# A change to a kernel

A Trainium2 kernel in raw Bass. Each change is traced through the code before it is run; then its result is given, and at the end why.

## The inputs

From the reference program:

~~~python
D_MODEL = 1024
BATCH = 1
SEQ = 512
DEPTH = 2
DEC_BATCH = 8
DEC_SEQ = 4
PAST_LEN = 2048
PAGE_SIZE = 128
N_META = 16
BLOCK = 128
META_PAD = BLOCK - N_META
CHUNK_A = 128
CHUNK_C = 64
H_A = 4
DK_A = 128
DV_A = 128
H_B = 8
DH_B = 64
H_C = 4
DK_C = 128
DV_C = 256
GATE_RANK = 16
GATE_TAU = 16.0
SB_BIAS_INIT = -6.5
D_FF = 4 * D_MODEL
N_EVEN = (DEPTH + 1) // 2
N_ODD = DEPTH // 2
MIX_EVEN = H_A * DV_A + H_B * DH_B
MIX_ODD = H_C * DV_C
EVEN_SPLITS = (H_A * DK_A, H_A * DK_A, H_A * DV_A, H_A * DV_A, H_A, H_A, H_B * DH_B, H_B * DH_B, H_B * DH_B)
ODD_SPLITS = (H_C * DK_C, H_C * DK_C, H_C * DV_C, H_C * DV_C, GATE_RANK)
EVEN_IN = sum(EVEN_SPLITS)
ODD_IN = sum(ODD_SPLITS)
EPS = 1e-6
kernel_name = "hybrid_mlstm_stickbreak_gla_decode_step"
f32 = jnp.float32
_drawn_inputs = setup_inputs
def setup_inputs(seed: int = 0) -> dict:
    key = jax.random.key(seed)
    ks = jax.random.split(key, 24)
    n_pages = PAST_LEN // PAGE_SIZE
    n_pool = (DEC_BATCH * n_pages * 5) // 4
    nrm = jax.random.normal
    page_table = jax.random.permutation(ks[8], n_pool)[:DEC_BATCH * n_pages].reshape(DEC_BATCH, n_pages).astype(jnp.int32)
    b_gate_even = jnp.concatenate([0.1 * nrm(ks[12], (N_EVEN, H_A)), 3.0 + 0.1 * nrm(ks[13], (N_EVEN, H_A))], axis=-1)
    return {
        "x_prompt": nrm(ks[0], (BATCH, SEQ, D_MODEL), f32),
        "x_sample": nrm(ks[1], (DEC_BATCH, DEC_SEQ, D_MODEL), f32),
        "cache_sb_k": nrm(ks[2], (N_EVEN, n_pool, PAGE_SIZE, H_B, DH_B), f32),
        "cache_sb_v": nrm(ks[3], (N_EVEN, n_pool, PAGE_SIZE, H_B, DH_B), f32),
        "state_mlstm_c": nrm(ks[4], (N_EVEN, DEC_BATCH, H_A, DK_A, DV_A), f32),
        "state_mlstm_n": nrm(ks[5], (N_EVEN, DEC_BATCH, H_A, DK_A), f32),
        "state_mlstm_m": nrm(ks[6], (N_EVEN, DEC_BATCH, H_A), f32),
        "state_gla_s": 0.1 * nrm(ks[7], (N_ODD, DEC_BATCH, H_C, DK_C, DV_C), f32),
        "page_table": page_table,
        "meta_tokens": nrm(ks[9], (N_META, D_MODEL), f32),
        "norm_gains": 1.0 + 0.02 * nrm(ks[10], (DEPTH, 4, D_MODEL), f32),
        "w_in_even": nrm(ks[11], (N_EVEN, D_MODEL, EVEN_IN), f32) * D_MODEL ** -0.5,
        "b_gate_even": b_gate_even,
        "b_sb_even": SB_BIAS_INIT + 0.3 * nrm(ks[23], (N_EVEN, H_B), f32),
        "g_head_even": 1.0 + 0.02 * nrm(ks[14], (N_EVEN, H_A * DV_A), f32),
        "w_out_even": nrm(ks[15], (N_EVEN, MIX_EVEN, D_MODEL), f32) * MIX_EVEN ** -0.5,
        "w_in_odd": nrm(ks[16], (N_ODD, D_MODEL, ODD_IN), f32) * D_MODEL ** -0.5,
        "w_gate_up_odd": nrm(ks[17], (N_ODD, GATE_RANK, H_C * DK_C), f32) * GATE_RANK ** -0.5,
        "b_gate_up_odd": 0.1 * nrm(ks[18], (N_ODD, H_C * DK_C), f32),
        "g_head_odd": 1.0 + 0.02 * nrm(ks[19], (N_ODD, H_C * DV_C), f32),
        "w_out_odd": nrm(ks[20], (N_ODD, MIX_ODD, D_MODEL), f32) * MIX_ODD ** -0.5,
        "w_up": nrm(ks[21], (DEPTH, D_MODEL, D_FF), f32) * D_MODEL ** -0.5,
        "w_down": nrm(ks[22], (DEPTH, D_FF, D_MODEL), f32) * D_FF ** -0.5,
    }
def setup_inputs(seed=0):
    import zlib
    import numpy as np
    out = dict(_drawn_inputs(seed))
    spreads = {}
    factors = {}
    for name, (base, spread) in spreads.items():
        noise = np.random.default_rng([zlib.crc32(name.encode()), seed]).standard_normal(out[name].shape)
        drawn = base * np.exp(spread * noise) if base else spread * noise
        out[name] = __import__('jax').numpy.asarray(drawn.astype(out[name].dtype))
    for name, factor in factors.items():
        out[name] = (out[name] * factor).astype(out[name].dtype)
    return out
~~~

## The kernel

This version passes the check below. Parts that the changes do not touch are left out, as marked.

~~~python
from contextlib import ExitStack
import numpy as np
import concourse.bass as bass
from concourse import mybir
D = 1024
P = 128
KB = D // P
SEQ, N_META, DEC_B, DEC_T = 512, 16, 8, 4
N_SAMP = DEC_B * DEC_T
N_TOK = SEQ + N_SAMP + N_META
HALF = N_TOK // 2
N_TILE = SEQ // P
SAMP0, META0 = SEQ, SEQ + N_SAMP
T4 = N_SAMP + N_META
H_A, H_B, H_C = 4, 8, 4
DH_B = 64
DV_C = 256
N_PAGES = 16
D_FF = 4 * D
EPS = 1e-6
N_EVEN_BLK = 28
QA, KA, VA, OA, QB, KBB, VB = range(0, 28, 4)
N_ODD_BLK = 24
QC, KC, VC, RC = 0, 4, 8, 16
SLAB_TILES = 16
SLAB = SLAB_TILES * P
MLP_GROUPS = D_FF // 512
S_EVEN, S_OUT, S_MLP, S_ODD = 14, 4, 4 * MLP_GROUPS, 12
# ... lines 29 to 67 left out
class Own:
    def __init__(self, eng, sem):
        self.eng, self.sem, self.n, self.loop, self.per = eng, sem, 0, 0, 0
    def link(self, ins):
        self.n += 1
        ins.then_inc(self.sem, 1)
        self.eng.wait_ge(self.sem, self.loop + self.n)
    def start(self, i, per):
        self.loop, self.per, self.n0 = i * per, per, self.n
    def end(self, trips):
        assert self.n - self.n0 == self.per, f"steps per iteration: {self.n - self.n0}"
        self.n, self.loop = self.n0 + trips * self.per, 0
def build(nc, x, weights, w_gate, w_gdn, w_gup, k_cache, v_cache, pages, c_in, gla_in, m_in, gains, g_even, g_odd,
# ... lines 81 to 85 left out
    with ctx:
        sbuf0 = (nc.sbuf_base + 63) // 64 * 64
        def at(name, off, shape, dt=f32):
            return nc.alloc_sbuf_tensor_at(name, shape, dt, offset=sbuf0 + off)
        def sem(name):
            return ctx.enter_context(nc.semaphore(name))
        ROW = N_TOK * 4
        o_hT = 0
        o_M = o_hT + KB * ROW
        o_xn = o_M + 24 * ROW
        o_raw = o_xn + KB * ROW
        o_hi = o_raw + 2 * SLAB * 4
        o_lo = o_hi + 2 * SLAB * 4
# ... lines 99 to 110 left out
        pj = at("pj", o_pj, [P, N_EVEN_BLK, N_TOK])
# ... lines 112 to 120 left out
        bsr = at("bsr", o_s + 384, [P, 32])
# ... lines 122 to 125 left out
        ptab = at("ptab", o_s + 640, [1, P], i32)
# ... lines 127 to 130 left out
        ones = cst[:, C_ONE:C_ONE + P]
        after = cst[:, C_U:C_U + P]
        strict = cst[:, C_SBM:C_SBM + P]
        ps = ctx.enter_context(nc.psum_tensor("ps", [P, 8, 512], f32))
# ... lines 135 to 139 left out
        ext = at("ext", o, [H_A, 3, DEC_B, 5]); o += 512
# ... lines 141 to 155 left out
        hx = at("hx", o, [P, 5, P + 1]); o += 2624
        hn = at("hn", o, [P, 5, P]); o += 2560
        kwm = at("kwm", o, [N_SAMP, DEC_B, P]); o += 4096
        so = at("so", o_s + 1184, [P, N_TOK])
# ... lines 160 to 180 stand in the diff
        z = at("z", o, [P, WA]); o += 4 * WA
        lz = at("lz", o, [P, WA]); o += 4 * WA
        sp = at("sp", o, [P, WA]); o += 4 * WA
        qz = at("qz", o, [P, 2, N_TOK]); o += 2 * ROW
        assert o <= o_pj + 16 * ROW
        o = o_xn
# ... lines 187 to 192 stand in the diff
        own = None
# ... lines 194 to 200 stand in the diff
        def expv(act, out, in_, **k):
            return act.activation(out, in_, ACT.Exp, **k)
        RAW = [sem("raw0"), sem("raw1")]
        CREDIT = 16
        def load_pairs(sp_, first, last):
            with sp_.Fori(first // 2, last // 2) as i:
                for par in range(2):
                    sp_.wait_ge(S["lo"], i * 2 + (par + 1))
                    sp_.dma_start(raw[:, par], weights[bass.ds(i * 2 + par, 1), :, :, :]
# ... lines 210 to 213 left out
        def split_lo(dve, half_s, par):
            dve.wait_ge(S["hi"], half_s * 2 + (par + 1))
            dve.tensor_tensor(wlo[:, par], raw[:, par], whi[:, par].bitcast(f32), ALU.subtract).then_inc(S["lo"], 1)
        def product(pe, out, par, t, hi, lo, first, last):
            pe.matmul(out, whi[:, par, t, :], hi, start=first, stop=False)
            pe.matmul(out, whi[:, par, t, :], lo, start=False, stop=False)
            return pe.matmul(out, wlo[:, par, t, :], hi, start=False, stop=last)
        NS = {"even": S_EVEN, "out0": S_OUT, "odd": S_ODD, "out1": S_OUT}
        PJ0 = {"even": 0, "out0": S_EVEN, "odd": S_EVEN + S_OUT, "out1": S_EVEN + S_OUT + S_ODD}
        COLS = [slice(0, HALF), slice(HALF, N_TOK)]
        def proj_pe(pe, name):
            s0, n0 = SLAB0[name], PJ0[name]
            with pe.Fori(0, NS[name] // 2) as i:
                for par in range(2):
                    pe.wait_ge(S["lo"], i * 2 + (s0 + par + 3))
                    for f in range(2):
                        for h in range(2):
                            bank = 4 * par + 2 * f + h
                            pe.wait_ge(S[("pj_act", "pj_dve")[h]], i * 4 + (2 * n0 + 2 * par + f + 1 + CREDIT - 4))
# ... lines 233 to 235 left out
                            mm.then_inc(S["pj_done"], 1)
        def proj_act(act, name):
            s0, n0 = SLAB0[name], PJ0[name]
            with act.Fori(0, NS[name] // 2) as i:
                for par in range(2):
                    act.wait_ge(S["pj_done"], i * 8 + (4 * (n0 + par) + CREDIT))
                    split_hi(act, i + (s0 + par + 1) // 2, 1 - par)
                    for f in range(2):
                        act.wait_ge(S["pj_done"], i * 8 + (4 * (n0 + par) + 2 * f + 1 + CREDIT))
                        act.activation(pj[:, bass.ds(i * 4 + (2 * par + f), 1), COLS[0]], ps[:, 4 * par + 2 * f, 0:HALF],
                                       ACT.Copy).then_inc(S["pj_act"], 1)
        def proj_dve(dve, name):
            s0, n0 = SLAB0[name], PJ0[name]
            with dve.Fori(0, NS[name] // 2) as i:
                for par in range(2):
                    split_lo(dve, i + (s0 + par + 1) // 2, 1 - par)
                    for f in range(2):
                        dve.wait_ge(S["pj_done"], i * 8 + (4 * (n0 + par) + 2 * f + 2 + CREDIT))
                        dve.tensor_copy(pj[:, bass.ds(i * 4 + (2 * par + f), 1), COLS[1]],
                                        ps[:, 4 * par + 2 * f + 1, 0:HALF]).then_inc(S["pj_dve"], 1)
        def pj_all(eng, name):
            n = 2 * (PJ0[name] + NS[name]) + CREDIT
            eng.wait_ge(S["pj_act"], n)
            eng.wait_ge(S["pj_dve"], n)
        def mlp_pe(pe, L):
            s0, d0, u0 = SLAB0[f"mlp{L}"], 128 * L + CREDIT, 64 * L
            with pe.Fori(0, MLP_GROUPS) as g:
                for par in range(2):
                    pe.wait_ge(S["lo"], g * 4 + (s0 + par + 3))
                    for f in range(2):
                        for h in range(2):
                            j = 4 * par + 2 * f + h
                            pe.wait_ge(S["d_dve"], g * 16 + (d0 - 8 + j + 1))
# ... lines 269 to 272 left out
                for par in range(2):
                    pe.wait_ge(S["lo"], g * 4 + (s0 + par + 5))
                    for h in range(2):
                        if par == 0:
                            pe.wait_ge(S["u_lo"], g * 8 + (u0 + 9 + h))
                        for d in range(4):
# ... lines 279 to 281 left out
                            else:
                                pe.wait_ge(S["d_dve"], g * 16 + (d0 + j + 1))
# ... lines 284 to 287 left out
        def mlp_act(act, L):
            s0, d0, u0 = SLAB0[f"mlp{L}"], 128 * L + CREDIT, 64 * L
            def group(g, last=False):
                for par in range(2):
# ... lines 292 to 296 left out
                    for f in range(2):
                        for h in range(2):
                            j = 4 * par + 2 * f + h
                            act.wait_ge(S["up_done"], g * 8 + (u0 + j + 1))
                            act.wait_ge(S["u_lo"], g * 8 + (u0 + j + 1))
# ... lines 302 to 335 left out
                            dve.tensor_tensor(y, ps[:, 4 * h + d, 0:HALF], y, ALU.add).then_inc(S["d_dve"], 1)
# ... lines 337 to 363 left out
        def prenorm_dve(dve, n, L, g, q):
            for h in range(2):
                dve.wait_ge(S["n_rs"], 2 * n + h + 1)
                for k in range(KB):
                    ins = dve.scalar_tensor_tensor(xn[:, k, COLS[h]], hT[:, k, COLS[h]], gn[:, L, g, k:k + 1],
# ... lines 369 to 376 left out
        def postnorm_dve(dve, n, L, g):
            for h in range(2):
                dve.wait_ge(S["n_rs"], 2 * n + h + 1)
                for k in range(KB):
                    ins = dve.scalar_tensor_tensor(xn[:, k, COLS[h]], pj[:, k, COLS[h]], gn[:, L, g, k:k + 1],
# ... lines 382 to 543 left out
        def mlstm_act(act):
            with act.Fori(0, H_A) as i:
                act.wait_ge(S["m_cp"], i + 1)
                act.activation(so[:, :], pj[:, bass.ds(i + OA, 1), :].rearrange("p a n -> p (a n)"), ACT.Exp, scale=-1.0).then_inc(S["m_a"], 1)
# ... lines 548 to 550 left out
                act.activation(so[:, :], so[:, :], ACT.Exp, scale=-1.0).then_inc(S["m_so"], 1)
# ... lines 552 to 557 left out
                for c in range(5):
                    ins = act.activation(sT[:, 0:P], hn[:, c, :], ACT.Square, accum_out=ssq[:, c:c + 1])
                    ins.then_inc(S["m_sq"], 1)
# ... lines 561 to 563 left out
                act.activation(rs5[:, :], rs5[:, :], ACT.Exp, scale=-0.5).then_inc(S["m_rs"], 1)
# ... lines 565 to 613 left out
        def new_pe(pe):
# ... lines 615 to 621 left out
            pe.matmul(ps[0:N_SAMP, 5, 0:256], after[0:N_SAMP, 0:N_SAMP], spn[:, :], start=True, stop=True).then_inc(S["d_A"], 1)
# ... lines 623 to 626 left out
        def softplus_act(act, src, dst, s, k0):
            act.activation(dst, src, ACT.Abs).then_inc(s, 1)
            act.wait_ge(s, k0 + 1)
            act.activation(dst, dst, ACT.Exp, scale=-1.0).then_inc(s, 1)
            act.wait_ge(s, k0 + 2)
            n = dst.shape[0]
            return act.activation(dst, dst, ACT.Ln, bias=one[0:n, 0:1])
        def new_act(act):
            act.wait_ge(S["d_zs"], 1)
            softplus_act(act, zn[:, :], ln_[:, :], S["a_x"], 0).then_inc(S["d_l"], 1)
            act.wait_ge(S["d_t"], 1)
            act.activation(zn[:, :], zn[:, :], ACT.Exp).then_inc(S["d_e"], 1)
        def new_dve(dve):
            own.link(dve.memset(qbd[:, :, :, :], 0.0))
            for r, c in ((0, 0), (64, 4)):
                ins = dve.tensor_copy(qbd[r:r + 64, :, :, c:c + 4],
# ... lines 643 to 645 left out
            ins.then_inc(S["d_q"], 1)
# ... lines 647 to 650 left out
            v4 = lambda a: a.rearrange("p (s h t) -> p s h t", h=2, t=DEC_T)
            for p in range(4):
                ins = dve.scalar_tensor_tensor(v3(col(zn, p)), v3(ps[0:N_SAMP, 5, 64 * p:64 * p + 64]), DH_B ** -0.5,
                                               bsr[0:N_SAMP, 8 * p:8 * p + 8].rearrange("p (o c) -> p o c", o=1)
                                               .to_broadcast([N_SAMP, DEC_B, 8]), ALU.mult, ALU.add)
            ins.then_inc(S["d_zs"], 1)
            dve.wait_ge(S["d_l"], 1)
            own.link(dve.scalar_tensor_tensor(spn[:, :], zn[:, :], 0.0, ln_[:, :], ALU.max, ALU.add))
            own.link(dve.scalar_tensor_tensor(zn[:, :], zn[:, :], 0.0, ln_[:, :], ALU.min, ALU.subtract))
            msk = cst[0:N_SAMP, C_NEWM:C_NEWM + N_SAMP].rearrange("p (s o t) -> p s o t", o=1, t=DEC_T)\
                .to_broadcast([N_SAMP, DEC_B, 2, DEC_T])
            for p in range(4):
                ins = dve.tensor_tensor(v4(col(spn, p)), v4(col(spn, p)), msk, ALU.mult)
            ins.then_inc(S["d_sp"], 1)
            dve.wait_ge(S["d_A"], 1)
            dve.tensor_tensor(zn[:, :], zn[:, :], ps[0:N_SAMP, 5, 0:256], ALU.subtract).then_inc(S["d_t"], 1)
            dve.wait_ge(S["d_e"], 1)
            for p in range(4):
                ins = dve.tensor_tensor(v4(col(zn, p)), v4(col(zn, p)), msk, ALU.mult)
# ... lines 670 to 749 stand in the diff
        META = slice(WZ, WZ + SEQ)
        METAQ = slice(WZ + SEQ, WA)
        def pair_dve(dve, i):
            blk = lambda b: pj[:, bass.ds(i + b, 1), :].rearrange("p a n -> p (a n)")
            dve.memset(qz[:, :, :], 0.0)
            dve.tensor_copy(bh[:, :], bsb[:, bass.ds(i * 2, 2)])
            own.link(dve.tensor_copy(kP[:, :], blk(KBB)))
            dve.tensor_copy(vF[:, :], blk(VB))
            for j in range(2):
                r = 64 * j
                ins = dve.tensor_copy(qz[r:r + 64, j, :], pj[r:r + 64, bass.ds(i + QB, 1), :].rearrange("p a n -> p (a n)"))
                if j == 0:
                    own.link(ins)
            ins.then_inc(S["a_in"], 1)
            dve.wait_ge(S["v_tr"], i + 1)
            dve.tensor_copy(vP[:, 0:4, :], ps[:, 4, :].rearrange("p (c n) -> p c n", n=P))
            dve.tensor_copy(vP[0:N_META, 4, :], ps[0:N_META, 2, 384:512]).then_inc(S["v_ev"], 1)
        def pz_pe(pe, i, j):
            if j == 0:
                pe.wait_ge(S["a_in"], i + 1)
                for c in range(4):
                    pe.transpose(ps[:, 4, P * c:P * c + P], vF[:, P * c:P * c + P], ident)
                pe.transpose(ps[0:N_META, 2, 384:512], vF[:, META0:N_TOK], ident).then_inc(S["v_tr"], 1)
                pe.wait_ge(S["v_ev"], i + 1)
            else:
                pe.wait_ge(S["a_t"], i * 2 + 1)
            for k in range(4):
                b, c = ZB[k]
                pe.matmul(ps[:, b, c:c + WID[k]], kP[:, P * k:P * k + P], qz[:, j, P * k:SEQ], start=True, stop=True)
            pe.matmul(ps[0:N_META, 3, 0:SEQ], kP[:, META0:N_TOK], qz[:, j, 0:SEQ], start=True, stop=True)
            pe.matmul(ps[0:N_META, 1, 384:400], kP[:, META0:N_TOK], qz[:, j, META0:N_TOK], start=True, stop=True)\
              .then_inc(S["a_z"], 1)
        def pz_act(act, i, j):
            act.wait_ge(S["a_z"], i * 2 + (j + 1))
            if j == 1:
                act.wait_ge(S["a_w"], i * 2 + 1)
            c = DH_B ** -0.5
            for dst, src in ((z[:, 0:512], ps[:, 0, :]), (z[:, 512:896], ps[:, 1, 0:384]), (z[:, 896:WZ], ps[:, 2, 0:384])):
                ins = act.activation(dst, src, ACT.Identity, scale=c, bias=bh[:, j:j + 1])
# ... lines 789 to 794 stand in the diff
        FULL = [(slice(0, P), slice(0, WZ)), (slice(0, N_META), slice(WZ, WA))]
        def diag_mask(dve, buf):
            for k in range(4):
                dve.tensor_tensor(buf[:, KOFF[k]:KOFF[k] + P], buf[:, KOFF[k]:KOFF[k] + P], strict, ALU.mult)
            return dve.tensor_tensor(buf[0:N_META, METAQ], buf[0:N_META, METAQ], strict[0:N_META, 0:N_META], ALU.mult)
        def psp_dve(dve, i, j):
            dve.wait_ge(S["a_l"], i * 2 + (j + 1))
            for r, c in FULL:
                own.link(dve.scalar_tensor_tensor(sp[r, c], z[r, c], 0.0, lz[r, c], ALU.max, ALU.add))
                own.link(dve.scalar_tensor_tensor(z[r, c], z[r, c], 0.0, lz[r, c], ALU.min, ALU.subtract))
            diag_mask(dve, sp).then_inc(S["a_sp"], 1)
        def suffixes_pe(pe, i, j):
            pe.wait_ge(S["a_sp"], i * 2 + (j + 1))
            for k in range(4):
                b, c = ZB[k]
                pe.matmul(ps[:, b, c:c + WID[k]], after, sp[:, KOFF[k]:KOFF[k] + WID[k]], start=True, stop=k == 3)
                for l in range(k + 1, 4):
                    o_ = P * (l - k)
                    pe.matmul(ps[:, b, c + o_:c + WID[k]], ones, sp[:, KOFF[l]:KOFF[l] + WID[l]], start=False, stop=l == 3)
            pe.matmul(ps[0:N_META, 3, 0:SEQ], after[0:N_META, 0:N_META], sp[0:N_META, META], start=True, stop=False)
            for l in range(4):
                pe.matmul(ps[0:N_META, 3, P * l:SEQ], ones[:, 0:N_META], sp[:, KOFF[l]:KOFF[l] + WID[l]],
                          start=False, stop=l == 3)
            pe.matmul(ps[0:N_META, 1, 384:400], after[0:N_META, 0:N_META], sp[0:N_META, METAQ], start=True, stop=True)\
              .then_inc(S["a_A"], 1)
        def psub_dve(dve, i, j):
            dve.wait_ge(S["a_A"], i * 2 + (j + 1))
            for dst, src in (((slice(0, P), slice(0, 512)), ps[:, 0, :]), ((slice(0, P), slice(512, 896)), ps[:, 1, 0:384]),
                             ((slice(0, P), slice(896, WZ)), ps[:, 2, 0:384]), ((slice(0, N_META), META), ps[0:N_META, 3, :]),
                             ((slice(0, N_META), METAQ), ps[0:N_META, 1, 384:400])):
                ins = dve.tensor_tensor(lz[dst], z[dst], src, ALU.subtract)
            ins.then_inc(S["a_t"], 1)
        def pexp_act(act, i, j):
            act.wait_ge(S["a_t"], i * 2 + (j + 1))
            for r, c in FULL:
                ins = act.activation(lz[r, c], lz[r, c], ACT.Exp)
            ins.then_inc(S["a_e"], 1)
        def pmask_dve(dve, i, j):
            dve.wait_ge(S["a_e"], i * 2 + (j + 1))
            diag_mask(dve, lz).then_inc(S["a_w"], 1)
        def pv_prompt_pe(pe, i, j):
            pe.wait_ge(S["a_w"], i * 2 + (j + 1))
            if j == 1:
                pe.wait_ge(S["a_o"], i * 2 + 1)
            pe.matmul(ps[:, 4, :], vP[0:N_META, 4, :], lz[0:N_META, META], start=True, stop=False)
            for k in range(4):
                pe.matmul(ps[:, 4, P * k:SEQ], vP[:, k, :], lz[:, KOFF[k]:KOFF[k] + WID[k]], start=False, stop=k == 3)
            pe.matmul(ps[:, 2, 384:400], vP[0:N_META, 4, :], lz[0:N_META, METAQ], start=True, stop=True).then_inc(S["a_v"], 1)
        def pout_dve(dve, i, j):
            dve.wait_ge(S["a_v"], i * 2 + (j + 1))
            r = slice(64 * j, 64 * j + 64)
# ... lines 846 to 900 stand in the diff
        cum = at("cum", o_M + 12 * ROW, [P, H_C, N_TOK])
        o = o_M + 16 * ROW
        AT = at("AT", o, [P, 5, H_C, P]); o += 5 * H_C * P * 4
        sfin = at("sfin", o, [P, H_C, DV_C])
# ... lines 905 to 908 left out
        assert o <= o_xn
        o = o_M + 8 * ROW
# ... lines 911 to 954 left out
        def lgate_act(act):
# ... lines 956 to 958 left out
            for h in range(H_C):
                for k in range(2):
                    ins = act.activation(cum[:, h, COLS[k]], ps[:, 2 * h + k, 0:HALF], ACT.Identity, scale=-1.0,
                                         bias=nbg[:, h:h + 1])
            ins.then_inc(S["g_a"], 1)
            act.wait_ge(S["g_a"], 1)
            softplus_act(act, flat(cum[:, :, :]), flat(E[:, :, :]), S["g_a"], 1).then_inc(S["g_l"], 1)
            for l, w in enumerate(LEVELS[:-1]):
                act.wait_ge(S["g_ex"], l + 1)
                e = E[:, :, 0:SEQ] if w > 8 else E[:, :, :]
                act.activation(e, e, ACT.Exp, scale=1.0 / TAU).then_inc(S["g_E"], 1)
            act.wait_ge(S["g_x"], 7)
            act.activation(E[:, :, :], cum[:, :, :], ACT.Exp, scale=-1.0 / TAU).then_inc(S["g_E"], 1)
            act.wait_ge(S["g_ex"], 8)
            act.activation(E[:, :, :], E[:, :, :], ACT.Exp, scale=1.0 / TAU).then_inc(S["g_E"], 1)
            for a, b, c in ((0, 4, cum[:, :, P - 1:SEQ:P]), (4, 12, cum[:, :, SAMP0 + DEC_T - 1:META0:DEC_T]),
                            (12, 13, cum[:, :, N_TOK - 1:N_TOK])):
                act.activation(el[:, :, a:b], c, ACT.Exp, scale=-1.0 / TAU).then_inc(S["g_el"], 1)
        def level_dve(dve, l):
# ... lines 978 to 994 left out
            dve.tensor_tensor(sl(E[:, :, :], hi), r, sl(cum[:, :, :], hi), ALU.subtract).then_inc(S["g_ex"], 1)
# ... lines 996 to 1058 left out
        def gla_dve(dve):
            with dve.Fori(0, H_C // 2) as i:
                own.start(i, 20)
                for j in range(2):
# ... lines 1063 to 1071 left out
                    dve.tensor_copy(gqm[:, :].rearrange("p (s c) -> p s c", c=52)[:, :, 0:4],
                                    gq[:, SAMP0:META0].rearrange("p (s t) -> p s t", t=DEC_T)).then_inc(S["h_cp"], 1)
# ... lines 1074 to 1079 left out
                    dve.tensor_tensor(gkm[:, :, :], KT[0:N_SAMP, 4:5, :].to_broadcast([N_SAMP, DEC_B, P]),
                                      cst[0:N_SAMP, C_SEQM:C_SEQM + DEC_B].rearrange("p (s o) -> p s o", o=1)
                                      .to_broadcast([N_SAMP, DEC_B, P]), ALU.mult).then_inc(S["h_kv"], 1)
# ... lines 1083 to 1088 left out
                    dve.tensor_copy(sfin[:, bass.ds(hd, 1), :], Ss[:, 4:5, :]).then_inc(S["h_S"], 1)
                    dve.wait_ge(S["h_t4"], n)
                    for s in range(DEC_B):
                        b, o_ = SKV[s]
                        ins = dve.scalar_tensor_tensor(s0b[:, j, s, :], s0b[:, j, s, :], elh[:, 4 + s:5 + s],
                                                       ps[:, b, o_:o_ + DV_C], ALU.mult, ALU.add)
                    ins.then_inc(S["h_s0"], 1)
                    dve.wait_ge(S["h_rs"], n)
                    for c in range(4):
                        ins = dve.tensor_scalar(on[:, c, :], ps[:, 4 + c // 2, (c % 2) * DV_C:(c % 2 + 1) * DV_C],
# ... lines 1099 to 1104 left out
                    for b in range(2):
# ... lines 1106 to 1108 left out
                        ins = dve.scalar_tensor_tensor(blk[:, SEQ:N_TOK], ps[:, 0, T4 * b:T4 * b + T4], gos[:, b:b + 1],
                                                       sr[:, b, SEQ:N_TOK], ALU.mult, ALU.mult)
                    ins.then_inc(S["h_mix"], 1)
# ... lines 1112 to 1114 left out
        def gla_act(act):
            with act.Fori(0, H_C // 2) as i:
                for j in range(2):
# ... lines 1118 to 1120 left out
                    act.activation(sr[:, :, :], rr, ACT.Exp, scale=-1.0).then_inc(S["h_a"], 1)
# ... lines 1122 to 1124 left out
                    act.activation(sr[:, :, :], sr[:, :, :], ACT.Exp, scale=-1.0).then_inc(S["h_sg"], 1)
# ... lines 1126 to 1133 left out
                    act.activation(grs[:, :], grs[:, :], ACT.Exp, scale=-0.5).then_inc(S["h_rs"], 1)
# ... lines 1135 to 1177 left out
        SLD = [sem("sld0"), sem("sld1")]
# ... lines 1179 to 1181 left out
        def _(sp_):
            for half in range(2):
                sp_.dma_start(hT[:, 4 * half:4 * half + 4, :], x[:, 4 * half:4 * half + 4, :]).then_inc(S["xld"], 16)
            for dst, src in ((cst[:, :], const), (gn[:, :, :, :], gains), (gev[:, :], g_even), (god[:, :], g_odd),
                             (bgu[:, :], b_gup), (bsb[:, :], b_sb), (bsr[:, :], b_sbrow), (bg[:, :], b_gate),
                             (ptab[:, :], pages), (mst[:, :], m_in), (wg[:, :, :], w_gate)):
# ... lines 1188 to 1195 stand in the diff
        def _(pool):
            pool.wait_ge(S["pj_done"], 4 * S_EVEN + CREDIT)
            pool.dma_start(rows[:, R_RST, :], reset[0:H_A, :]).then_inc(S["rst"], 16)
            pool.dma_start(c0[:, :, :, :], c_in).then_inc(S["c0ld"], 16)
            pool.wait_ge(S["pj_act"], 2 * S_EVEN + CREDIT)
            pool.wait_ge(S["pj_dve"], 2 * S_EVEN + CREDIT)
            for b in range(2):
                pool.dma_start(kv_out[:, 4 * b:4 * b + 4, :], pj[:, KBB + 4 * b:KBB + 4 * b + 4, :]).then_inc(S["out"], 16)
# ... lines 1204 to 1210 left out
            pool.sem_inc(S["scr_free"], 2)
# ... lines 1212 to 1214 left out
            pool.wait_ge(S["pj_done"], 4 * (PJ0["odd"] + S_ODD) + CREDIT)
# ... lines 1216 to 1226 left out
            pool.dma_start(s_prompt.rearrange("h p n -> p h n"), sfin[:, :, :]).then_inc(S["sst"], 16)
            pool.wait_ge(S["sst"], 16 * (H_C + 1))
            pool.sem_inc(S["sfree"], 1)
            pool.wait_ge(S["n_h"], 8)
            pool.dma_start(y_out, hT[:, :, :]).then_inc(S["out"], 16)
# ... lines 1232 to 1238 stand in the diff
            gates_pe(pe)
            pe.wait_ge(S["n_lo"], 2)
            proj_pe(pe, "even")
            rows_pe(pe)
            mlstm_pe(pe)
# ... lines 1244 to 1261 left out
            norm_pe(pe, 5)
            norm_pe(pe, 6)
            pe.wait_ge(S["n_lo"], 12)
            mlp_pe(pe, 1)
# ... lines 1266 to 1271 stand in the diff
            split_hi(act, 0, 0)
            norm_act(act, 0, hT, split=0)
            gates_act(act)
            proj_act(act, "even")
            rows_act(act)
            mlstm_act(act)
# ... lines 1278 to 1284 stand in the diff
            norm_act(act, 1, pj[:, 0:8, :])
            act.wait_ge(S["n_h"], 2)
            norm_act(act, 2, hT, split=1)
            mlp_act(act, 0)
            act.wait_ge(S["d_dve"], 128 + CREDIT)
            norm_act(act, 3, pj[:, 0:8, :])
# ... lines 1291 to 1301 left out
            norm_act(act, 5, pj[:, 0:8, :])
# ... lines 1303 to 1305 left out
            act.wait_ge(S["d_dve"], 256 + CREDIT)
            norm_act(act, 7, pj[:, 0:8, :])
        @block.vector
        def _(dve):
# ... lines 1310 to 1321 left out
            dve.wait_ge(S["scr_free"], 2)
# ... lines 1323 to 1410 left out
~~~

## The check

Each version is built for the chip and then run in the instruction-level simulator with its race detector on. The run must end, and the outputs must be finite and agree with the reference within bounds. A version can fail by a data race, a semaphore race, a deadlock, NaN or inf, wrong values, a read of memory that it has not written, or a refusal by the build. The simulator fills memory that was never written with NaN and refuses most reads of bytes that still belong to an earlier tile. The race detector takes semaphore waits and drains, with what follows from them, as order. Queue order serves between TensorE's matmuls and transposes, except in the row-tile case below; on another engine it does not order a compute instruction's write after an earlier compute instruction's read, whatever the distance. It also counts as data races, when nothing orders them, two engines on one PSUM bank and 32-partition quadrant, reads included; two matmuls from different row tiles of one tiling mode into one bank and quadrant; and two Pool instructions in which different Q7 cores both read or both write the same 16 partitions, the cores being counted from each operand's start partition. A wait on an engine's compute instruction covers its earlier compute instructions. Most reads of SBUF or PSUM bytes last written under another tensor's name are refused, padding included.

## Change 1, to the kernel above

~~~diff
--- before.py
+++ after.py
@@ -160,21 +160,22 @@
         cfin = at("cfin", o, [P, H_A, P + 1]); o += 2080
         assert o <= o_xn
         c0 = at("c0", o_xn, [P, H_A, DEC_B, P + 1])
-        o = o_M
-        kbuf = at("kbuf", o, [P, 2, 4, 4, P]); o += 16384
-        vbuf = at("vbuf", o, [P, 2, 4, 512]); o += 16384
+        PG = N_PAGES // 4
+        GB = PG * 4 * P * 4
+        ROWN = 4 * DEC_B
+        kbuf = [at(f"kbuf{g}", (o_hi + GB, o_lo + GB, o_M, o_M + GB)[g], [P, PG, 4, P]) for g in range(4)]
+        vbuf = [at(f"vbuf{g}", o_M + (2 + g) * GB, [P, PG, 4 * P]) for g in range(4)]
+        o = o_M + 6 * GB
         qbd = at("qbd", o, [P, 4, DEC_B, 8]); o += 1024
-        zg = at("zg", o, [P, 2, P]); o += 1024
-        lg = at("lg", o, [P, 2, P]); o += 1024
-        sg = at("sg", o, [P, 2, P]); o += 1024
-        ssg = at("ssg", o, [P, 2, P]); o += 1024
-        acc = at("acc", o, [P, 32]); o += 128
         zn = at("zn", o, [N_SAMP, 256]); o += 1024
         ln_ = at("ln_", o, [N_SAMP, 256]); o += 1024
         spn = at("spn", o, [N_SAMP, 256]); o += 1024
+        assert o <= o_xn
+        o = o_raw
+        zg = at("zg", o, [P, N_PAGES, ROWN]); o += 2048
+        lg = at("lg", o, [P, 2, N_PAGES, ROWN]); o += 4096
         osn = at("osn", o, [P, 256]); o += 1024
-        vnew = at("vnew", o, [N_SAMP, 4, P]); o += 2048
-        assert o <= o_xn
+        assert o <= o_raw + SLAB * 4
         o = o_pj + 4 * ROW
         WZ = 1280
         WA = WZ + SEQ + N_META
@@ -187,6 +188,10 @@
         kP = at("kP", o, [P, N_TOK]); o += ROW
         vF = at("vF", o, [P, N_TOK]); o += ROW
         vP = at("vP", o, [P, 5, P]); o += 2560
+        vnew = at("vnew", o, [N_SAMP, 4, P]); o += 2048
+        sg = at("sg", o, [P, ROWN, 1 + N_PAGES]); o += 2176
+        ssg = at("ssg", o, [P, ROWN, 1 + N_PAGES]); o += 2176
+        smk = at("smk", o, [P, ROWN, 1 + N_PAGES]); o += 2176
         bh = at("bh", o, [P, 2]); o += 32
         assert o <= o_raw
         KOFF = [0, 512, 896, 1152]
@@ -194,7 +199,7 @@
         NAMES = """scr_free mout xld cld out hi lo used pj_done pj_act pj_dve gate gate_ev up_done dn_done
             u_act u_hi u_lo d_dve n_sq n_ss n_rs n_xn n_hi n_lo n_h dve act rst rows1 rows2 gt gts_ok
             m_cp m_tr m_bc m_qk m_si m_kv m_qm m_D m_so m_S m_kvs m_in m_C m_it m_hn m_rs m_y m_yt m_end
-            a_in a_q a_z a_l a_sp a_A a_t a_w a_v a_o b_pt kv0 kv1 kv_used b_z b_zs b_l b_sp b_A b_t b_w b_pv b_ev
+            a_in a_q a_z a_l a_sp a_A a_t a_w a_v a_o b_pt k_used v_used b_z b_zs b_l b_sp b_A b_t b_w b_pv b_ev
             v_tr v_ev r_a r_e c0ld m_a m_sq d_q d_z d_sp d_A d_w d_o d_zs d_l d_t d_e a_x a_x2 a_e b_x wgl gd_ps gd_ok g_lg g_nb g_a g_l g_ex g_E g_el g_x g_p g_c grst h_cp h_tr h_kv h_kvs h_S h_t4 h_s0 h_rs h_y h_yt h_mix h_a h_sg h_o h_q h_b sst sfree
             """.split()
         S = {n: sem(n) for n in NAMES}
@@ -670,80 +675,88 @@
             ins.then_inc(S["d_w"], 1)
             dve.wait_ge(S["d_o"], 1)
             own.link(dve.tensor_copy(osn[:, :], ps[:, 7, 0:256]))
-        def load_pages(sp_):
-            with sp_.Fori(0, DEC_B // 2) as i:
-                for k in range(8):
-                    sp_.wait_ge(S["kv_used"], i * 8 + (k + 1))
-                    for a in range(4):
-                        at_ = (k // 4) * N_PAGES + 4 * (3 - k % 4) + a
-                        page = sp_.value_load(ptab[0:1, bass.ds(i * (2 * N_PAGES) + at_, 1)], min_val=0, max_val=N_POOL - 1)
-                        sp_.dma_start(kbuf[:, k % 2, a, :, :].rearrange("p b n -> p (b n)"),
-                                      k_cache[bass.ds(page, 1), :, :].rearrange("a p n -> (a p) n")).then_inc(KV[k % 2], 16)
-                        sp_.dma_start(vbuf[:, k % 2, a, :],
-                                      v_cache[bass.ds(page, 1), :, :].rearrange("a p n -> (a p) n")).then_inc(KV[k % 2], 16)
-        KV = [S["kv0"], S["kv1"]]
+        KLD = [sem(f"kld{g}") for g in range(4)]
+        VLD = [sem(f"vld{g}") for g in range(4)]
         N_POOL = k_cache.shape[0]
-        def qk_pe(pe, i, k):
-            pe.wait_ge(KV[k % 2], i * 512 + 128 * (k // 2 + 1))
-            if k >= 2:
-                pe.wait_ge(S["b_t"], i * 8 + (k - 1))
-            for a in range(4):
-                for p in range(4):
-                    mm = pe.matmul(ps[:, 5 + k % 2, 32 * a + 8 * p:32 * a + 8 * p + 8], kbuf[:, k % 2, a, p, :],
-                                   qbd[:, p, bass.ds(i * 2 + k // 4, 1), :].rearrange("p s c -> p (s c)"), start=True, stop=True)
-            mm.then_inc(S["b_z"], 1)
-        def suffix_pe(pe, i, k):
-            pe.wait_ge(S["b_sp"], i * 8 + (k + 1))
-            pe.matmul(ps[:, 5 + k % 2, P:2 * P], after, sg[:, k % 2, :], start=True, stop=False)
-            pe.matmul(ps[:, 5 + k % 2, P:2 * P], ones, ssg[:, k % 2, :], start=False, stop=True).then_inc(S["b_A"], 1)
-        def pv_pe(pe, i, k):
-            pe.wait_ge(S["b_w"], i * 8 + (k + 1))
-            if k == 4:
-                pe.wait_ge(S["b_ev"], i * 2 + 1)
-            for a in range(4):
-                for p in range(4):
-                    mm = pe.matmul(ps[:, 7, 8 * p:8 * p + 8], vbuf[:, k % 2, a, P * p:P * p + P],
-                                   lg[:, k % 2, 32 * a + 8 * p:32 * a + 8 * p + 8], start=(k % 4, a, p) == (0, 0, 0),
-                                   stop=(k % 4, a, p) == (3, 3, 3), skip_group_check=True)
-            mm.then_inc(S["kv_used"], 1)
-        def page_act(act, i, k):
-            act.wait_ge(S["b_zs"], i * 8 + (k + 1))
-            softplus_act(act, zg[:, k % 2, :], lg[:, k % 2, :], S["b_x"], i * 16 + 2 * k).then_inc(S["b_l"], 1)
-        def page_exp(act, i, k):
-            act.wait_ge(S["b_t"], i * 8 + (k + 1))
-            act.activation(lg[:, k % 2, :], lg[:, k % 2, :], ACT.Exp).then_inc(S["b_w"], 1)
-        def page_dve(dve, i, k):
-            q = k % 2
-            if k % 4 == 0:
-                own.link(dve.memset(acc[:, :], 0.0))
-                own.link(dve.tensor_copy(acc[0:N_SAMP, :].rearrange("p (b c) -> p b c", c=8),
-                                         spn[:, :].rearrange("p (b s c) -> p b s c", s=DEC_B, c=8)
-                                         [:, :, bass.ds(i * 2 + k // 4, 1), :].rearrange("p b s c -> p b (s c)")))
-            dve.wait_ge(S["b_z"], i * 8 + (k + 1))
-            dve.scalar_tensor_tensor(zg[:, q, :].rearrange("p (a c) -> p a c", c=32),
-                                     ps[:, 5 + q, 0:P].rearrange("p (a c) -> p a c", c=32), DH_B ** -0.5,
-                                     bsr[:, :].rearrange("p (o c) -> p o c", o=1).to_broadcast([P, 4, 32]),
+        def load_group(sp_, cache, buf, ready, used, i, u, g):
+            for a in range(PG):
+                at_ = u * N_PAGES + N_PAGES - 1 - (PG * g + a)
+                page = sp_.value_load(ptab[0:1, bass.ds(i * (2 * N_PAGES) + at_, 1)], min_val=0, max_val=N_POOL - 1)
+                if a == 0:
+                    sp_.wait_ge(S[used], i * 8 + (4 * u + g + 1))
+                sp_.dma_start(buf[g][:, a].rearrange("p b n -> p (b n)") if buf is kbuf else buf[g][:, a],
+                              cache[bass.ds(page, 1), :, :].rearrange("a p n -> (a p) n")).then_inc(ready[g], 16)
+        def load_k(sp_, i, u, g):
+            load_group(sp_, k_cache, kbuf, KLD, "k_used", i, u, g)
+        def load_v(sp_, i, u, g):
+            load_group(sp_, v_cache, vbuf, VLD, "v_used", i, u, g)
+        def load_step(sp_, i, u, last=False):
+            for half in range(2):
+                for g in (2 * half, 2 * half + 1):
+                    if not last:
+                        load_k(sp_, i, u + 1, g)
+                for g in (2 * half, 2 * half + 1):
+                    load_v(sp_, i, u, g)
+        def qk_pe(pe, i, u):
+            for g in range(4):
+                pe.wait_ge(KLD[g], i * 128 + 64 * (u + 1))
+                for a in range(PG):
+                    for p in range(4):
+                        c = ROWN * (PG * g + a) + 8 * p
+                        mm = pe.matmul(ps[:, 5, c:c + 8], kbuf[g][:, a, p, :],
+                                       qbd[:, p, bass.ds(i * 2 + u, 1), :].rearrange("p s c -> p (s c)"),
+                                       start=True, stop=True)
+                mm.then_inc(S["k_used"], 1)
+        def suffix_pe(pe, i, u):
+            pe.wait_ge(S["b_sp"], i * 2 + (u + 1))
+            out = ps[:, 6, :].rearrange("p (c a) -> p c a", a=N_PAGES)
+            pe.matmul(out, after, sg[:, :, 1:1 + N_PAGES], start=True, stop=False)
+            pe.matmul(out, ones, ssg[:, :, 0:N_PAGES], start=False, stop=True).then_inc(S["b_A"], 1)
+        def pv_pe(pe, i, u, half):
+            if half == 0:
+                pe.wait_ge(S["b_w"], i * 2 + (u + 1))
+                pe.wait_ge(S["b_ev"], i * 2 + (u + 1))
+            for g in (2 * half, 2 * half + 1):
+                pe.wait_ge(VLD[g], i * 128 + 64 * (u + 1))
+                for a in range(PG):
+                    for p in range(4):
+                        mm = pe.matmul(ps[:, 7, 8 * p:8 * p + 8], vbuf[g][:, a, P * p:P * p + P],
+                                       lg[:, u % 2, PG * g + a, 8 * p:8 * p + 8], start=(g, a, p) == (0, 0, 0),
+                                       stop=(g, a, p) == (3, PG - 1, 3), skip_group_check=True)
+                mm.then_inc(S["v_used"], 1)
+        def page_act(act, i, u):
+            act.wait_ge(S["b_zs"], i * 2 + (u + 1))
+            if u:
+                act.wait_ge(S["v_used"], i * 8 + 4 * u)
+            softplus_act(act, zg[:, :, :], lg[:, u % 2], S["b_x"], i * 4 + 2 * u).then_inc(S["b_l"], 1)
+        def page_exp(act, i, u):
+            act.wait_ge(S["b_t"], i * 2 + (u + 1))
+            act.activation(lg[:, u % 2], lg[:, u % 2], ACT.Exp).then_inc(S["b_w"], 1)
+        def page_z_dve(dve, i, u):
+            dve.wait_ge(S["k_used"], i * 8 + (4 * u + 8))
+            dve.scalar_tensor_tensor(zg[:, :, :], ps[:, 5, :].rearrange("p (a c) -> p a c", c=ROWN), DH_B ** -0.5,
+                                     bsr[:, :].rearrange("p (o c) -> p o c", o=1).to_broadcast([P, N_PAGES, ROWN]),
                                      ALU.mult, ALU.add).then_inc(S["b_zs"], 1)
-            dve.wait_ge(S["b_l"], i * 8 + (k + 1))
-            own.link(dve.scalar_tensor_tensor(sg[:, q, :], zg[:, q, :], 0.0, lg[:, q, :], ALU.max, ALU.add))
-            dve.scalar_tensor_tensor(zg[:, q, :], zg[:, q, :], 0.0, lg[:, q, :], ALU.min, ALU.subtract)
-            pg = lambda b, a: b[:, q, 32 * a:32 * a + 32]
-            own.link(dve.tensor_copy(pg(ssg, 3), acc[:, :]))
-            for a in (3, 2, 1):
-                own.link(dve.tensor_tensor(pg(ssg, a - 1), pg(ssg, a), pg(sg, a), ALU.add))
-            dve.tensor_tensor(acc[:, :], pg(ssg, 0), pg(sg, 0), ALU.add).then_inc(S["b_sp"], 1)
-            dve.wait_ge(S["b_sp"], i * 8 + (k + 1))
-        def page_sub(dve, i, k):
-            q = k % 2
-            dve.wait_ge(S["b_A"], i * 8 + (k + 1))
-            dve.tensor_tensor(lg[:, q, :], zg[:, q, :], ps[:, 5 + q, P:2 * P], ALU.subtract).then_inc(S["b_t"], 1)
-        def page_out(dve, i, k):
-            dve.wait_ge(S["kv_used"], i * 8 + (k + 3))
+            dve.tensor_copy(sg[0:N_SAMP, :, 0:1].rearrange("p (b c) o -> p b (c o)", c=8),
+                            spn[:, :].rearrange("p (b s c) -> p b s c", s=DEC_B, c=8)
+                            [:, :, bass.ds(i * 2 + u, 1), :].rearrange("p b s c -> p b (s c)"))
+            dve.wait_ge(S["b_l"], i * 2 + (u + 1))
+            own.link(dve.scalar_tensor_tensor(sg[:, :, 1:].rearrange("p c a -> p a c"), zg[:, :, :], 0.0, lg[:, u % 2],
+                                              ALU.max, ALU.add))
+            f2 = lambda a: a[:, :, :].rearrange("p c a -> p (c a)")
+            dve.tensor_tensor_scan(f2(ssg), f2(smk), f2(sg), 0.0, ALU.mult, ALU.add).then_inc(S["b_sp"], 1)
+            dve.scalar_tensor_tensor(zg[:, :, :], zg[:, :, :], 0.0, lg[:, u % 2], ALU.min, ALU.subtract)
+        def page_sub(dve, i, u):
+            dve.wait_ge(S["b_A"], i * 2 + (u + 1))
+            dve.tensor_tensor(lg[:, u % 2], zg[:, :, :], ps[:, 6, :].rearrange("p (c a) -> p a c", a=N_PAGES), ALU.subtract)\
+               .then_inc(S["b_t"], 1)
+        def page_out(dve, i, u):
+            dve.wait_ge(S["v_used"], i * 8 + (4 * u + 8))
             for r, c in ((0, 0), (64, 4)):
-                ins = dve.tensor_tensor(pj[r:r + 64, QB:QB + 4, bass.ds(i * (2 * DEC_T) + (SAMP0 + DEC_T * (k // 4)), DEC_T)],
+                ins = dve.tensor_tensor(pj[r:r + 64, QB:QB + 4, bass.ds(i * (2 * DEC_T) + (SAMP0 + DEC_T * u), DEC_T)],
                                         ps[r:r + 64, 7, 0:32].rearrange("p (b c) -> p b c", c=8)[:, :, c:c + 4],
                                         osn[r:r + 64, :].rearrange("p (b s c) -> p b s c", s=DEC_B, c=8)
-                                        [:, :, bass.ds(i * 2 + k // 4, 1), c:c + 4].rearrange("p b s c -> p b (s c)"), ALU.add)
+                                        [:, :, bass.ds(i * 2 + u, 1), c:c + 4].rearrange("p b s c -> p b (s c)"), ALU.add)
             ins.then_inc(S["b_ev"], 1)
         WID = [SEQ - P * k for k in range(4)]
         ZB = [(0, 0), (1, 0), (2, 0), (2, 256)]
@@ -789,6 +802,7 @@
             for dst, src in ((z[0:N_META, META], ps[0:N_META, 3, :]), (z[0:N_META, METAQ], ps[0:N_META, 1, 384:400])):
                 ins = act.activation(dst, src, ACT.Identity, scale=c, bias=bh[0:N_META, j:j + 1])
             ins.then_inc(S["a_x2"], 1)
+        def psoft_act(act, i, j):
             act.wait_ge(S["a_x2"], i * 10 + (5 * j + 1))
             softplus_act(act, z[:, 0:WZ], lz[:, 0:WZ], S["a_x2"], i * 10 + (5 * j + 1))
             softplus_act(act, z[0:N_META, WZ:WA], lz[0:N_META, WZ:WA], S["a_x2"], i * 10 + (5 * j + 3)).then_inc(S["a_l"], 1)
@@ -846,55 +860,57 @@
             blk = pj[r, bass.ds(i + QB, 1), :].rearrange("p a n -> p (a n)")
             dve.tensor_scalar(blk[:, 0:SEQ], ps[r, 4, :], 1.0, None, ALU.mult)
             dve.tensor_scalar(blk[:, META0:N_TOK], ps[r, 2, 384:400], 1.0, None, ALU.mult).then_inc(S["a_o"], 1)
+        def turns(eng, step, own_steps=None):
+            with eng.Fori(0, 3) as i:
+                if own_steps:
+                    own.start(i, own_steps)
+                for u in range(2):
+                    step(i, u, False)
+                if own_steps:
+                    own.end(3)
+            for u in range(2):
+                step(3, u, u == 1)
+        def load_pages(sp_):
+            turns(sp_, lambda i, u, last: load_step(sp_, i, u, last))
         def attn_pe(pe):
-            with pe.Fori(0, 4) as i:
-                for k in range(8):
-                    qk_pe(pe, i, k)
-                    if k:
-                        pv_pe(pe, i, k - 1)
-                    j = k // 4
-                    if k % 4 == 0:
-                        pz_pe(pe, i, j)
-                    if k % 4 == 2:
-                        suffixes_pe(pe, i, j)
-                    suffix_pe(pe, i, k)
-                    if k % 4 == 3:
-                        pv_prompt_pe(pe, i, j)
-                pv_pe(pe, i, 7)
+            def step(i, u, last):
+                pz_pe(pe, i, u)
+                suffix_pe(pe, i, u)
+                if not last:
+                    qk_pe(pe, i, u + 1)
+                pv_pe(pe, i, u, 0)
+                suffixes_pe(pe, i, u)
+                pv_pe(pe, i, u, 1)
+                pv_prompt_pe(pe, i, u)
+            qk_pe(pe, 0, 0)
+            turns(pe, step)
         def attn_act(act):
-            with act.Fori(0, 4) as i:
-                for k in range(8):
-                    j = k // 4
-                    if k:
-                        page_exp(act, i, k - 1)
-                    page_act(act, i, k)
-                    if k % 4 == 0:
-                        pz_act(act, i, j)
-                    if k % 4 == 2:
-                        pexp_act(act, i, j)
-                page_exp(act, i, 7)
+            def step(i, u, last):
+                pz_act(act, i, u)
+                page_exp(act, i, u)
+                psoft_act(act, i, u)
+                if not last:
+                    page_act(act, i, u + 1)
+                pexp_act(act, i, u)
+            page_act(act, 0, 0)
+            turns(act, step)
         def attn_dve(dve):
-            with dve.Fori(0, 4) as i:
-                own.start(i, 54)
-                for k in range(8):
-                    j = k // 4
-                    if k == 0:
-                        pair_dve(dve, i)
-                    if k:
-                        page_sub(dve, i, k - 1)
-                    page_dve(dve, i, k)
-                    if k == 4:
-                        page_out(dve, i, 3)
-                    if k % 4 == 1:
-                        psp_dve(dve, i, j)
-                    if k % 4 == 2:
-                        psub_dve(dve, i, j)
-                    if k % 4 == 3:
-                        pmask_dve(dve, i, j)
-                        pout_dve(dve, i, j)
-                page_sub(dve, i, 7)
-                page_out(dve, i, 7)
-                own.end(4)
+            def step(i, u, last):
+                if u == 0:
+                    pair_dve(dve, i)
+                page_sub(dve, i, u)
+                psp_dve(dve, i, u)
+                if not last:
+                    page_z_dve(dve, i, u + 1)
+                psub_dve(dve, i, u)
+                pmask_dve(dve, i, u)
+                pout_dve(dve, i, u)
+                page_out(dve, i, u)
+            dve.memset(sg[:, :, 0:1], 0.0)
+            own.link(dve.memset(smk[:, :, :], 1.0))
+            own.link(dve.memset(smk[:, :, 0:1], 0.0))
+            page_z_dve(dve, 0, 0)
+            turns(dve, step, 12)
         LEVELS = [64, 32, 16, 8, 4, 2, 1, 0]
         X = [at("X0", o_M, [P, H_C, N_TOK]), at("X1", o_M + 4 * ROW, [P, H_C, N_TOK])]
         E = at("E", o_M + 8 * ROW, [P, H_C, N_TOK])
@@ -1188,8 +1204,13 @@
                 sp_.dma_start(dst, src).then_inc(S["cld"], 16)
             load_pairs(sp_, 0, SLAB0["out0"] + 2)
             sp_.wait_ge(S["cld"], 16 * N_CONST)
-            sp_.wait_ge(S["scr_free"], 1)
+            sp_.wait_ge(S["pj_done"], 4 * S_EVEN + CREDIT)
+            for g in range(4):
+                if g == 2:
+                    sp_.wait_ge(S["scr_free"], 1)
+                load_k(sp_, 0, 0, g)
             load_pages(sp_)
+            sp_.wait_ge(S["b_ev"], 9)
             load_pairs(sp_, SLAB0["out0"] + 2, N_SLABS)
             sp_.wait_ge(S["out"], 16 * N_OUT)
         @block.gpsimd
@@ -1232,7 +1253,7 @@
         @block.tensor
         def _(pe):
             for name, n in (("lo", 2), ("pj_done", CREDIT), ("pj_act", CREDIT), ("pj_dve", CREDIT), ("dn_done", CREDIT),
-                            ("d_dve", CREDIT), ("u_lo", 2), ("kv_used", 2)):
+                            ("d_dve", CREDIT), ("u_lo", 2), ("k_used", 4), ("v_used", 4), ("b_ev", 1)):
                 pe.sem_inc(S[name], n)
             pe.wait_ge(S["cld"], 16 * N_CONST)
             norm_pe(pe, 0)
@@ -1266,6 +1287,7 @@
             norm_pe(pe, 7)
         @block.scalar
         def _(act):
+            act.preload_act_table_set("natural_log_exp_and_others")
             act.wait_ge(S["xld"], 32)
             act.wait_ge(S["cld"], 16 * N_CONST)
             act.wait_ge(S["rows1"], 1)
@@ -1278,7 +1300,7 @@
             new_act(act)
             attn_act(act)
             act.wait_ge(S["a_o"], 8)
-            act.wait_ge(S["b_ev"], 8)
+            act.wait_ge(S["b_ev"], 9)
             split_mix_act(act, 1, ((0, 0), (QB, 4)))
             proj_act(act, "out0")
             pj_all(act, "out0")
~~~

### Trace

1. The hunks in order.
- Layout: `kbuf` and `vbuf` become four tensors each. `kbuf0/1` lie at `o_hi + GB` and `o_lo + GB`. `zg`, `lg` and `osn` move to `o_raw`; `vnew`, `sg`, `ssg` and `smk` follow `vP`.
- Semaphores: `k_used` and `v_used` replace `kv_used`, with new `KLD[g]` and `VLD[g]`; `b_ev` gains a credit.
- Page functions: one turn per sequence of 16 pages. Bank 5 holds scores, bank 6 suffixes, bank 7 values.
- `psoft_act` is split from `pz_act`.
- `attn_*`: new order within a step, with three looped trips and an unrolled fourth.
- SP prologue: `pj_done`, then `scr_free`, then a wait for `b_ev` 9.
- Credits on PE: 4, 4 and 1. A table preload is added on ACT, and its final `b_ev` wait becomes 9.

2. Space. GB = 4·4·128·4 = 8192 bytes. From `o_M`: 6·8192 + 1024 + 3·1024 = 53248, against 24·2240 = 53760. In `raw[:, 0]`: 2048 + 4096 + 1024 = 7168, against 8192. From `o_xn`: 2240 + 2240 + 2560 + 2048 + 3·2176 + 32 = 15648, against 17920. All three fit.

3. Do the borrowed slab halves still hold live weights? SP loads up to `SLAB0["out0"] + 2`, so slabs 14 and 15 stand in `raw`. The last even trip splits slab 14 into half 0 of `whi` and `wlo`, which leaves `raw[:, 0]`, `whi[:, 1]` and `wlo[:, 1]` spare. Slab 13's reads of half 1 end at `pj_done` 4·14 + 16 = 72, which SP waits for before `kbuf0/1`. `raw[:, 0]` is reloaded only after `b_ev` 9. DVE's own read in `split_lo` is followed by linked instructions before `osn` and `zg`. This closes.

4. Load counts. Turn n, group g waits `k_used` at 4n + g + 1. The credit is 4 and each turn adds 4, so that value is group g of turn n−1. `KLD[g]` gets 4·16 = 64 a turn, and PE waits i·128 + 64(u+1): 64, 128, and 512 at the last. At the end of a trip, u+1 = 2 gives i·128 + 192 and page offset 32, which is the next sequence; `last` skips it at turn 7. `v_used` runs alike. SP's step 1 interleaves K2 groups 0 and 1, V1 groups 0 and 1, then the rest. Each waits only for PE work in step 0, so PE's `qk_pe` in step 1 is fed. No cycle.

5. Is `lg` reused early? `page_act` for turn n waits `v_used` ≥ 4n, meaning that values of turn n−2 are done; turn 2 waits 8. The two softplus counts per turn match `i * 4 + 2 * u`. Good.

6. Same-engine hazards on DVE in `page_z_dve`. `b_sp` sits on the scan, before the final write of `zg`, so does `page_sub` read `zg` unordered? Between them lies `psub_dve`, which increments `a_t`; ACT then gives `a_e`, which `pmask_dve` waits for. That chain covers the `zg` write. For turn 0, the links in `pair_dve` cover it. The rewrite of `zg` for the next turn comes after `page_sub` and the links of `psp_dve`. `sg[:, :, 0:1]` is zeroed once; its first 32 partitions are copied each turn, before a link and then the scan. `smk` is linked. Closed.

7. Own steps: `pair_dve` 2, `psp_dve` 4 twice, `page_z_dve` 1 twice: 12, as `turns(dve, step, 12)` says.

8. Banks 5 to 7. `qk_pe` for u+1 follows `suffix_pe`, which waits `b_sp`, an increment after DVE's read of bank 5. `suffix_pe` for u+1 waits a `b_sp` that DVE issues after `page_sub` of u. `pv_pe` waits `b_ev` at n + 1 with credit 1, so `page_out` of n−1 has finished; 1 + 8 = 9 matches both new waits. These three are ordered.

9. Banks 0 to 4 keep their functions, but the order around them changed. Does `pz_pe(i, 1)` still come after `pout_dve(i, 0)`? The reader:
`dve.tensor_scalar(blk[:, META0:N_TOK], ps[r, 2, 384:400], ...)`, with r = 0:64, after `a_v`.
The writer: `pz_pe` with j = 1 waits only `pe.wait_ge(S["a_t"], i * 2 + 1)`, then for k = 2 and 3 writes `ps[:, 2, 0:256]` and `ps[:, 2, 256:384]` on all 128 partitions. The columns are disjoint, but the bank and the quadrants 0 and 1 are shared.

10. Trip i = 0 by hand. DVE in step 0: `psub_dve` raises `a_t` to 1, `pmask_dve` raises `a_w` to 1, then `pout_dve` waits `a_v` 1 and reads banks 4 and 2. PE in step 0 ends with `pv_prompt_pe(0, 0)`, which waits `a_w` 1 and raises `a_v` to 1. Step 1 begins at once with `pz_pe(0, 1)`: `a_t` ≥ 1 was met before `pmask_dve`. `a_o` is raised to 1 by `pout_dve`, but PE waits for it only in `pv_prompt_pe(0, 1)`, much later. No PE wait between `a_v` and the bank 2 matmuls depends on `pout_dve`.

11. What ordered this before? In the removed `attn_pe`, turn k = 4 ran `pv_pe(pe, i, 3)` before `pz_pe`. It waited `b_w` i·8 + 4, which came from `page_exp` 3 and so from `page_sub` 3, and DVE issued that after `pout_dve(i, 0)` in k = 3. The new step starts with `pz_pe`, so that chain went with the loop.

12. Could another line close it? `suffix_pe(i, 1)` comes after `pz_pe`. `pz_act(i, 1)` waits `a_z` and `a_w`, neither of which is ordered after `pout_dve(i, 0)`, so ACT's read of `ps[:, 2, 0:384]` is also unordered with DVE's. With j = 0 of the next i, `a_in` follows `pout_dve(i, 1)`, so only the middle of each trip is open. The Trainium skill's PSUM page says that two engines in one bank and quadrant collide whatever the columns, reads against reads included.

13. Weighing. Spaces, counts, loads and page banks close. The open place is bank 2 between PE's scores of the second head, and ACT's read of them, and DVE's output of the first. It occurs in trip 0 and in each later one, and no wait separates the two sides. The forecast is a data race of the PSUM bank kind, ahead of any wrong value.

Verdict before the run: it fails with a data race (chance of passing: 5 in 100).

### Result

The version failed with a data race.

~~~text
PsumBankConflict: PSUM bank conflict (core 0): DVE READ(ps) and the earlier PE WRITE(ps) both use PSUM bank 2, partitions 0-31, and nothing orders them: the earlier instruction is PE instruction #1892 and engine DVE is only synchronized with PE instructions through #1888.
Prior Instruction I-3160 :  PE Matmult out=[dt.float32@ps_set+1280:[[4096, 128], [1, 128]]] in=[dt.float32@qz_119_set+944:[[1120, 128], [1, 128]], dt.float32@kP_120_set+384:[[560, 128], [1, 128]]] start_tensor_calc=True stop_tensor_calc=True tile_size=(128, 128) tile_position=(0, 0) 
Current Instruction I-7425 : DVE TensorScalarPtr out=[dt.float32@pj_58_set:R[DVE_tmp_7423][[15680, 64], [1, 16]]] in=[dt.float32@ps_set+1408:[[4096, 64], [1, 16]], 1] op0=AluOpType.mult reverse0=False op1=AluOpType.bypass reverse1=False apply_transpose=False is_tensor_scalar_addr=False is_scalar_tensor_tensor=False is_tensor_tensor_scan=False negate_second_output=False  update:S[a_o]++1
~~~

## Trying a fix

Step 10 found it. PE I-3160 is the k = 2 score matmul of `pz_pe`, held only by `a_t`; DVE I-7425 is the `pout_dve` read that raises `a_o`. Bank 2 needs the second head's scores to wait for `a_o`; waiting in `pz_pe` also orders ACT's later read.

~~~diff
--- before.py
+++ after.py
@@ -786,5 +786,5 @@
                 pe.wait_ge(S["v_ev"], i + 1)
             else:
-                pe.wait_ge(S["a_t"], i * 2 + 1)
+                pe.wait_ge(S["a_o"], i * 2 + 1)
             for k in range(4):
                 b, c = ZB[k]
~~~

The count i * 2 + 1 is the first head's output in trip i, raised after `psub_dve` on the same engine, so `a_o` also covers what `a_t` did. `pz_act` follows through `a_z`. No cycle arises: `pout_dve` needs `a_v`, which PE raises in the preceding step, and its earlier waits are fed by that step too. The counts and spaces stay unchanged. The remaining risk is a hidden fault where moved buffers meet left-out lines, such as `vnew` over `c0`. Chance of passing: 84 in 100.

The patched version passed the check.

The run confirms that waiting for `a_o` removes the conflict, with no deadlock or wrong value in the simulator; the patched version was not run on a chip. One detail above the diff is wrong: I-3160 is the k = 3 score matmul, since it writes 128 columns at offset 1280, which is bank 2 from column 256, and reads `kP` at 384. The k = 2 matmul writes the 256 columns before them and was open in the same way. The patch cures the fault, because its wait stands before both. It gives up the overlap of `pout_dve(i, 0)` with the second head's scores, those in banks 0, 1 and 3 included, which did not share its banks. The `a_o` wait for j = 1 in `pv_prompt_pe` is now redundant.

## Why change 1 failed

The rule that decides the case is one bank and quadrant at a time, whatever the columns. It stands in the check's statement, and the Trainium skill's PSUM page agrees: a TensorE write against a VectorE read collides on the chip, with error 1004 and mostly wrong reads. A chip would be harmed when the accesses overlap. Before the change, the `b_w` wait of `pv_pe(pe, i, 3)` protected these lines.

The trace in hindsight. Steps 9 to 11 decided it, and they hold. The recounts hold too, among them 53248 of 53760 bytes, 7168 of 8192, 15648 of 17920, and 12 linked steps. Step 3 leans on `SLAB0`, whose definition is left out. Step 12's second pair, the ACT read of `ps[:, 2, 0:384]`, is not in the message; in the patched version `a_z` follows PE's wait for `a_o`, which orders it. The passing run bears out steps 3 to 8 for the simulator only.

To carry over. When a loop is reordered around kept PSUM functions, check for each bank and quadrant that the next access by another engine, a read included, is still ordered after the last one, since a wait in a removed block may have ordered them even where the columns are disjoint.
